# A change to a kernel

A Trainium2 kernel in raw Bass. Each change is traced through the code before it is run; then its result is given, and at the end why.

## The inputs

From the reference program:

~~~python
D_MODEL = 1024
BATCH = 1
SEQ = 256
DEPTH = 2
GRID_W = 64
CTX_LEN = 256
D_MIX = D_MODEL
HEAD_DIM = 64
CONV_CH = D_MIX // 4
CONV_K = 3
ATT_HEADS = D_MIX // 2 // HEAD_DIM
ATT_KV_HEADS = 2
ATT_GROUP = ATT_HEADS // ATT_KV_HEADS
WINDOW = 128
BLOCK = 128
GLA_HEADS = D_MIX // 4 // HEAD_DIM
GLA_DK = HEAD_DIM
GLA_DV = HEAD_DIM
GLA_RANK = 16
GLA_NORMALIZER = 16.0
GLA_CHUNK = 32
D_FF = ((8 * D_MODEL + 3 * 256 - 1) // (3 * 256)) * 256
N_MOD = 6
ROPE_BASE = 10000.0
EPS = 1e-6
COL_SIZES = (CONV_CH, CONV_CH, CONV_CH,
             ATT_HEADS * HEAD_DIM, ATT_KV_HEADS * HEAD_DIM, ATT_KV_HEADS * HEAD_DIM,
             GLA_HEADS * GLA_DK, GLA_HEADS * GLA_DK, GLA_HEADS * GLA_DV, GLA_HEADS * GLA_DV,
             2 * GLA_RANK)
N_IN = sum(COL_SIZES)
COL_SPLITS = tuple(int(v) for v in np.cumsum(COL_SIZES)[:-1])
N_MEM = 256
MLSTM_HEADS = 4
MLSTM_HEAD_DIM = D_MODEL // 16
MLSTM_WIDTH = MLSTM_HEADS * MLSTM_HEAD_DIM
MLSTM_CHUNK = 64
MLSTM_CONV = 4
def setup_inputs(seed=0):
    out = dict(first_inputs(seed))
    for name, value in second_inputs(seed + 1).items():
        if name != "x":
            out[name + "_2"] = value
    return out
def setup_inputs(seed=0):
    import zlib
    import numpy as np
    out = dict(_drawn_inputs(seed))
    spreads = {}
    factors = {'attn_sink': 3.886,
     'gla_norm_g': 3.989,
     'mlstm_b_i_2': 51.435,
     'conf_ln_b_2': 3.094,
     'norm_xattn_w_2': 3.54,
     'norm_final_w_2': 8.481,
     'mlstm_norm_w_2': 3.621}
    for name, (base, spread) in spreads.items():
        noise = np.random.default_rng([zlib.crc32(name.encode()), seed]).standard_normal(out[name].shape)
        drawn = base * np.exp(spread * noise) if base else spread * noise
        out[name] = __import__('jax').numpy.asarray(drawn.astype(out[name].dtype))
    for name, factor in factors.items():
        out[name] = (out[name] * factor).astype(out[name].dtype)
    return out
~~~

## The kernel

This version passes the check below. Parts that the changes do not touch are left out, as marked.

~~~python
from contextlib import ExitStack
import numpy as np
import concourse.bass as bass
from concourse import mybir
F32 = mybir.dt.float32
F32R = mybir.dt.float32r
U8 = mybir.dt.uint8
ALU = mybir.AluOpType
ACT = mybir.ActivationFunctionType
AX = mybir.AxisListType
P = 128
D = 1024
KT = D // P
T = 256
# ... lines 15 to 22 left out
SLOTS = 6
SPLITS = 3
# ... lines 25 to 34 left out
    at, n = {}, 0
    for layer in range(DEPTH):
# ... lines 37 to 39 left out
    for layer in range(DEPTH):
# ... lines 41 to 44 left out
        at[name, 0] = (n, n + width)
# ... lines 46 to 54 left out
LEVELS = 7
# ... lines 56 to 68 left out
    at = [n for n, kind in enumerate(kinds) if kind == "split"]
    return at[s] if s < len(at) else s - len(at) + len(kinds)
def build(nc, A, y_out):
    with ExitStack() as ctx:
# ... lines 73 to 87 left out
        Z = sb("Z", [P, FT * 2 * T])
# ... lines 89 to 110 left out
        def const(name, lo=0, hi=None):
            a, b = CONST[name]
            return cst[:, a + lo:(b if hi is None else a + hi)]
        def v(name, layer=0, lo=0, hi=None):
# ... lines 115 to 117 left out
        def sem(name):
            if name not in sems:
                sems[name] = ctx.enter_context(nc.semaphore(name))
            return sems[name]
        def await_next(e, name, n=1):
            k = seen[e.engine, name] = seen.get((e.engine, name), 0) + n
            e.wait_ge(sem(name), k)
        def base(e, name):
            return seen.get((e.engine, name), 0)
        def advance(e, name, n):
            seen[e.engine, name] = base(e, name) + n
# ... lines 129 to 142 left out
        def piece_slot(pe, it=0):
# ... lines 144 to 153 left out
        def split_ahead(e, who, more=1, it=0, upto=None):
            wanted[who] = wanted.get(who, AHEAD) + more
            end = wanted[who] if upto is None else min(wanted[who], upto)
            for s in range(splits.get(who, 0), end):
                n = split_place(s)
                raw, hi, lo = ring[:, n % SLOTS, :], ring_hi[:, s % SPLITS, :], ring_lo[:, n % SLOTS, :]
                if who == "act":
# ... lines 161 to 163 left out
                    e.activation(hi, raw, ACT.Copy).then_inc(sem("piece_rounded"), 1)
                else:
                    e.wait_ge(sem("piece_rounded"), s + 1 + it * LOOP)
                    e.tensor_tensor(lo, raw, hi.bitcast(F32), ALU.subtract).then_inc(sem("piece_split"), 1)
            splits[who] = end
        def mm(pe, *args, last_of=None, **kw):
            ins = pe.matmul(*args, **kw)
            if last_of:
                ins.then_inc(sem(last_of), 1)
            elif stream["release"]:
                ins.then_inc(sem("piece_used"), 1)
                stream["release"] = False
            return ins
# ... lines 177 to 180 left out
        def pe_products(pe, groups, ready, who=None, late=None, at=range(4), inside=lambda k: None, before=lambda g: None,
# ... lines 182 to 185 left out
            def term(g, k):
                terms, rows_, n, _, _ = groups[g]
                stationary, moving = terms[k]
                hi, lo = weights[g]
# ... lines 190 to 218 left out
        def take_products(e, me, groups, who=None, between=lambda g: None, upto=None, at=range(4)):
            for g, (_, rows_, n, evs, held) in enumerate(groups):
# ... lines 221 to 227 left out
                for ev in evs:
                    if ev[0] == "copy":
                        _, out, scale, a, b = ev
# ... lines 231 to 255 left out
        def copy(out, n, scale=1.0):
            return [("copy", out, scale, 0, n)]
        def feature_major(outs, a, b, scale=1.0, rows_=P):
# ... lines 259 to 291 left out
        def dve_sum_squares(dve, k, n0, n1, last, gained=False):
            dve.wait_ge(sem("squared"), base(dve, "squared") + k + 1)
# ... lines 294 to 300 left out
        def act_square_residual(n):
            def step(act, g):
                if g == 0:
                    act.preload_act_table_set("natural_log")
                for k in {3: (0, 1), 5: (2, 3), 7: (4, 5, 6, 7)}.get(g, ()):
                    act.wait_ge(sem("product_out_dve"), base(act, "product_out_dve") - g + k)
# ... lines 307 to 315 left out
        def act_rms(act, b, n0, n1, tile=0):
# ... lines 317 to 319 left out
            act.activation(rs, rs, ACT.Exp, scale=-0.5).then_inc(sem("inverse_rms"), 1)
        def act_apply_tile(act, segments, k):
            await_next(act, "normed")
            for a, b, gain, shift, rs in segments:
                hi, z = a_hi[:, k, a:b], hT[:, k, a:b]
# ... lines 325 to 333 left out
        def dve_rest_tile(dve, segments, k, ready):
            await_next(dve, "h_rounded")
            for a, b, gain, shift, rs in segments:
                hi, lo, z = a_hi[:, k, a:b].bitcast(F32), h_lo[:, k, a:b], hT[:, k, a:b]
# ... lines 338 to 370 left out
        def act_last_norm(act, pre):
# ... lines 372 to 378 left out
            act.activation(rs_last, rs_last, ACT.Exp, scale=-0.5).then_inc(sem("inverse_rms"), 1)
# ... lines 380 to 386 left out
        def act_split_mix(act, tiles, n):
            for k in tiles:
                act.activation(a_hi[:, k, 0:n], mixT[:, k, 0:n], ACT.Copy).then_inc(sem("mix_rounded"), 1)
        def dve_split_mix(dve, tiles, n):
            for k in tiles:
                await_next(dve, "mix_rounded")
                dve.tensor_tensor(mix_lo[:, k, 0:n], mixT[:, k, 0:n], a_hi[:, k, 0:n].bitcast(F32),
                                  ALU.subtract).then_inc(sem("mix_split"), 1)
# ... lines 395 to 463 left out
        def act_ffn(act, run, off, gains=None, between=lambda f: None, down_step=lambda j: None):
            act.preload_act_table_set("silu_and_others")
            for f in range(FT + 1):
                if f < FT:
# ... lines 468 to 471 left out
                    act.activation(up_rests(f), up_parts(run, f)[1], ACT.Copy).then_inc(sem("up_rest"), 1)
                if f >= 1:
                    act.wait_ge(sem("hidden_full"), run * FT + f)
                    act.activation(hid(f - 1, 0), hid(f - 1, 1, Z), ACT.Copy).then_inc(sem("hidden_rounded"), 1)
# ... lines 476 to 536 left out
        def pe_attention(pe, pairs, between=lambda i: None):
# ... lines 538 to 540 left out
            for i in range(n + MIX):
# ... lines 542 to 568 left out
                if i >= MIX:
# ... lines 570 to 577 left out
                    for b, e in turns:
                        rows_, at = p["place"][e]
# ... lines 580 to 587 left out
        def act_attention(act, pairs, between=lambda i: None):
            n = len(pairs)
            nm, td, mx, sk = (base(act, x) for x in ("neg_max", "turned", "mixed", "sink_put"))
            for i in range(n + MIX):
                if i < n:
# ... lines 593 to 596 left out
                    for e in range(2):
                        neg = cols(i, NEG_MAX)[:, e:e + 1]
                        if p["apart"]:
                            s = s_buf(p, i, e)[:, 0:p["nk"]]
                            act.activation(s, s, ACT.Exp, bias=neg).then_inc(sem("exps"), 1)
# ... lines 602 to 607 left out
                if 0 <= i - TURN < n:
# ... lines 609 to 611 left out
                    for e in range(2):
                        act.wait_ge(sem("turned"), td + 2 * j + e + 1)
                        act.activation(pt_buf(p, j, e)[:, 0:p["nk"]], bank[2 + e][:, 0:p["nk"]], ACT.Copy)\
                           .then_inc(sem("probs_turned"), 1)
                if i >= MIX:
                    p, j = pairs[i - MIX], i - MIX
                    act.wait_ge(sem("mixed"), mx + j + 1)
                    act.activation(p["out"], bank[4 + j % 2][:, 0:p["out"].shape[-1]], ACT.Copy)\
                       .then_inc(sem("heads_out"), 1)
                between(i)
            advance(act, "neg_max", n)
            advance(act, "turned", 2 * n)
            advance(act, "mixed", n)
            if pairs[0]["sinks"]:
                advance(act, "sink_put", 2 * n)
        def dve_attention(dve, pairs, between=lambda i: None):
            n = len(pairs)
            so, ex, td = (base(dve, x) for x in ("scores", "exps", "turned"))
# ... lines 630 to 670 left out
            advance(dve, "scores", 2 * n)
            advance(dve, "exps", 2 * n)
            advance(dve, "turned", 2 * n)
        def pool_sinks(pool, pairs, after):
            for other in ("pe", "act", "dve"):
                pool.wait_ge(sem(f"phase_{other}"), after)
            td = base(pool, "turned")
# ... lines 678 to 683 left out
            advance(pool, "turned", 2 * len(pairs))
# ... lines 685 to 687 left out
        def act_log_sigmoid(act, t):
            await_next(act, "neg_abs")
            link(act, act.activation(t, t, ACT.Exp))
            act.activation(t, t, ACT.Ln, bias=1.0).then_inc(sem("log1p"), 1)
        def b1_groups(layer):
# ... lines 693 to 699 left out
            for terms, rows_, width, _, held in feature_major([None], 0, 2 * T):
                g.append((terms, rows_, width, [("rows", lrT(d), 32 * d, 32 * d + 16) for d in range(2)], held))
# ... lines 702 to 704 left out
            for out, (terms, rows_, width, _, held) in zip((zt(15), zt(16)), feature_major([None, None], 0, n)):
                g.append((terms, rows_, width, [("function", out, ACT.Silu)], held))
# ... lines 707 to 722 left out
        def pe_mod_piece(pe, m):
# ... lines 724 to 730 left out
            for k in range(KT):
                q = slice(k % 4 * 32, k % 4 * 32 + 32)
# ... lines 733 to 739 left out
        def act_mod_rows(act, m):
            act.wait_ge(sem("mod_sums"), m + 1)
            act.activation(mod_row(m), rows_bank(m), ACT.Copy).then_inc(sem("mod_rows"), 1)
# ... lines 743 to 753 left out
        def pe_mod_add(pe, layer, b, m):
            ms = gathered(layer, b)
            w = whole_slot(pe)
            for k in range(KT):
                q = slice(k % 4 * 32, k % 4 * 32 + 32)
# ... lines 759 to 762 left out
        def act_rows_sum(act, layer, b):
            act.wait_ge(sem("mod_sums"), EARLY + 2 * layer + b + 1)
            act.activation(rows_m[:, b, :], rows_sum(b), ACT.Copy).then_inc(sem("mod_rows"), 1)
# ... lines 766 to 770 left out
        def dve_mod_take(dve, b, first, m0, m1):
            layer, p = divmod(m0, MOD_PIECES)
            n = m1 - m0
            for u in range(2):
                ins = dve.tensor_tensor(modT[:, layer, 2 * p + u:2 * (p + n):2, :],
                                        columns_of(b)[:, 32 * u + 2 * (m0 - first):32 * u + 2 * (m1 - first)]
                                        .rearrange("p (j s) -> p j s", s=2),
                                        v("b_mod", layer)[:, 2 * p + u:2 * (p + n):2].unsqueeze(2).to_broadcast([P, n, 2]),
                                        ALU.add)
            link(dve, ins)
            for i, name in ((0, "norm1"), (1, "norm2")):
                lo = 8 + 24 * i
                if 2 * p <= lo < 2 * (p + n):
                    ins = dve.scalar_tensor_tensor(a1[:, layer, i, :, :], modT[:, layer, lo:lo + 8, :], 1.0,
                                                   v(name, layer).unsqueeze(2).to_broadcast([P, KT, 2]),
# ... lines 786 to 825 left out
        def dve_first_take(dve, k):
            link(dve, dve.tensor_tensor(modT[:, 0, 0:16, :].rearrange("p (u k) s -> p u k s", u=2)[:, :, k, :],
                                        column_sums(k).rearrange("p (u s) -> p u s", s=2),
                                        v("b_mod", 0, 0, 16).rearrange("p (u k) -> p u k", u=2)[:, :, k:k + 1]
                                        .to_broadcast([P, 2, 2]), ALU.add))
            link(dve, dve.scalar_tensor_tensor(a1[:, 0, 0, k, :], modT[:, 0, 8 + k, :], 1.0,
                                               v("norm1", 0, k, k + 1).to_broadcast([P, 2]), ALU.add, ALU.mult))
        def dve_first(dve):
# ... lines 834 to 838 left out
            advance(dve, "squared", KT)
# ... lines 840 to 850 left out
        def dve_level_masks(dve):
            dve.wait_ge(sem("rest_in"), 48)
            dve.tensor_copy(lvl_mask[:, :, :].rearrange("p l n -> p (l n)"), Z[:, 20 * 2 * T:20 * 2 * T + LEVELS * P])
# ... lines 854 to 866 left out
        def b1_segment(layer, which, s, tile=0):
# ... lines 868 to 873 left out
        def pe_context_mean(pe):
            pe.wait_ge(sem("squared"), base(pe, "squared") + 5)
# ... lines 876 to 888 left out
        def pe_in_steps(pe, layer):
            def step(g):
                if g == GATES_IN:
                    pe_gla_gates(pe, layer)
                if g == TURNS:
# ... lines 894 to 897 left out
                    for t in range(4):
                        ins = pe.transpose(bank[7][:, t * P:(t + 1) * P], Zt[:, 18, t * P:(t + 1) * P], const("ident"))
# ... lines 900 to 905 left out
        def act_in_steps(act, layer):
            def step(g):
                if g in (GATES_IN + 1, GATES_IN + 2):
                    act_log_sigmoid(act, Z[:, 1024 * (g - GATES_IN - 1):1024 * (g - GATES_IN)])
                if g == TURNS + 1:
                    await_next(act, "values_turned")
                    act.activation(tok[:, :].rearrange("p (t n) -> p t n", t=4)[:, :, 0:P],
                                   bank[7].rearrange("p (t n) -> p t n", t=4), ACT.Copy).then_inc(sem("values_taken"), 1)
# ... lines 914 to 952 left out
        HALVES = (slice(0, HD), slice(HD, P))
        def b1_pairs(layer):
            pairs = []
            for s in range(2 if layer == 0 else 1):
                for t in range(4):
                    for q in range(TT):
                        at = slice(s * T + q * P, s * T + (q + 1) * P)
# ... lines 960 to 966 left out
                        pairs.append(dict(apart=None, nk=nk, mask=mask, init=sinks, sinks=sinks,
# ... lines 968 to 970 left out
                            place=[(r, slice(0, P)) for r in HALVES], out=mixT[:, 2 + t, at]))
            return pairs
        gB = [Zt[:, 18 + 2 * d:20 + 2 * d, :] for d in range(2)]
        gG = mixflat[:, 1024:3072].rearrange("p (t c) -> p t c", t=4)
        keys_at, queries_at = (Z[:, i * 1024:(i + 1) * 1024].rearrange("p (c n) -> p c n", c=2) for i in range(2))
        gE = [Z[:, (2 + i) * 1024:(3 + i) * 1024].rearrange("p (c n) -> p c n", c=2) for i in range(2)]
# ... lines 977 to 983 left out
        GQ, GK = Zt[:, 11:13, :], Zt[:, 13:15, :]
# ... lines 985 to 987 left out
        def pe_gla_gates(pe, layer):
            for t in range(4):
                for d in range(2):
                    ps = bank[4 + 2 * d + t // 2][:, (t % 2) * 256:(t % 2 + 1) * 256]
                    at = slice(32 * d, 32 * d + 17)
# ... lines 993 to 1004 left out
        def act_gla_decays(act):
            for d in range(2):
                for c in range(2):
                    await_next(act, "decays")
                    link(act, act.activation(gB[d][:, c, :], bank[4 + 2 * d + c][:, :], ACT.Copy))
                    edge = slice(P - 1, 512, P) if d == 0 else slice(0, 512, P)
                    act.activation(gD[:, d, :, c], gB[d][:, c, edge], ACT.Exp)
# ... lines 1012 to 1027 left out
        def gla_level(l, buf, n):
            h = 1 << l
            x = buf[:, :, 0:n].rearrange("p c (b u h) -> p c b u h", u=2, h=h)
            return x[:, :, :, 0, :], x[:, :, :, 1, :]
        def gram(t, h):
            return bank[2 * (t % 3) + h % 2][:, (2 * (t // 3) + h // 2) * P:(2 * (t // 3) + h // 2 + 1) * P]
        def grams(t):
            half = t // 3 * 2 * P
            return psum[:, 2 * (t % 3):2 * (t % 3) + 2, half:half + 2 * P].rearrange("p u (v n) -> p u v n", v=2)
        def by_bank(t):
            return gA[:, t].rearrange("p (v u) n -> p u v n", v=2)
        def in_level(layer, l):
            n = len(IN_LEVELS[layer])
            return IN_LEVELS[layer][l * n // 6:(l + 1) * n // 6] if l < 6 else ()
        def pe_gla_levels(pe, layer):
            tiles = range(4 if layer == 0 else 2)
            rd = base(pe, "gram_read")
            for t in tiles:
                if t == 3:
                    pe.wait_ge(sem("gram_read"), rd + 1)
                for h in range(4):
                    r = slice((h % 2) * HD, (h % 2 + 1) * HD)
                    mm(pe, gram(t, h), GK[r, h // 2, t * P:(t + 1) * P],
# ... lines 1051 to 1084 stand in the diff
                if l in (4, 5):
                    d = l - 4
                    for i, t in enumerate(KEY_TILES[d]):
                        edge = t * P + (P - 1 if d == 0 else 0)
                        for c in range(2):
# ... lines 1090 to 1095 stand in the diff
            def decay(l):
                h = 1 << l
                for d in range(2):
                    lo, hi = gla_level(l, gB[d], n)
                    e_lo, e_hi = gla_level(l, gE[d], n)
                    m = lo[:, :, :, h - 1:h] if d == 0 else hi[:, :, :, 0:1]
                    mb = m.to_broadcast([P, 2, n // (2 * h), h])
                    a, b, ea, eb = (hi, lo, e_hi, e_lo) if d == 0 else (lo, hi, e_lo, e_hi)
                    dve.tensor_tensor(ea, a, mb, ALU.subtract)
                    dve.tensor_tensor(eb, mb, b, ALU.subtract).then_inc(sem("level_decay"), 1)
            def scaled(l):
                q, k, keys, queries = (gla_level(l, x, n) for x in (GQ, GK, keys_at, queries_at))
                e = [gla_level(l, gE[d], n) for d in range(2)]
                await_next(dve, "level_exp", 2)
                for half in range(2):
                    dve.tensor_tensor(keys[half], k[half], e[half][half], ALU.mult)
                    ins = dve.tensor_tensor(queries[half], q[half], e[1 - half][half], ALU.mult)
# ... lines 1113 to 1127 stand in the diff
                else:
                    await_next(dve, "key_exp", 2)
                    for out, t0, t1 in ((gK[:, 0, :, 1:3, :], 2, 4), (gK[:, 1, :, :, :], 1, 4), (gK[:, 0, :, 0:1, :], 0, 1)):
                        k = GK[:, :, t0 * P:t1 * P].rearrange("p c (s n) -> p c s n", n=P)
# ... lines 1132 to 1143 stand in the diff
                   .then_inc(sem("queries_decayed"), 1)
            heads, levels = IN_HEADS[layer], IN_LEVELS[layer]
            await_next(dve, "mod_columns", 2)
            dve_mod_take(dve, 0, heads.start, heads.start, heads.stop)
            if layer == 0:
                dve_mod_take(dve, 1, levels.start, levels.start, MOD_PIECES)
                dve_mod_take(dve, 1, levels.start, MOD_PIECES, levels.stop)
            else:
                dve_mod_take(dve, 1, levels.start, levels.start, levels.stop)
# ... lines 1153 to 1156 left out
        def pe_gla_out(pe, layer):
            outs = (0, 1, 2, 3) if layer == 0 else (0, 1)
            def turn(b):
                await_next(pe, "keys_decayed")
                for j in (2 * b, 2 * b + 1):
                    d, t = STEPS[j]
                    for c in range(2):
                        ins = pe.transpose(kv(j)[:, c * P:(c + 1) * P], gK[:, d, c, KEY_TILES[d].index(t), :],
                                           const("ident"))
# ... lines 1166 to 1189 left out
            first = base(pe, "state_first")
            own = base(pe, "state")
            uses = [(i, d) for i in range(3) for d in range(2) if ORDER[d][i + 1] in outs]
            for i, d in uses:
# ... lines 1194 to 1196 left out
                else:
                    pe.wait_ge(sem("state"), own + 2 * (i - 1) + d + 1)
                for c in range(2):
                    for r in range(2):
                        rr = slice(r * HD, (r + 1) * HD)
# ... lines 1202 to 1204 left out
            advance(pe, "state_first", 2)
            advance(pe, "state", 4)
        def act_gla_out(act, layer):
            split_ahead(act, "act", 0)
            for b in range(3):
                await_next(act, "keys_turned")
                act.activation(gKt[:, 2 * b:2 * b + 2, :].rearrange("p j n -> p (j n)"), bank[4 + b][:, :], ACT.Copy)\
                   .then_inc(sem("keys_copied"), 1)
            for d in range(2):
                await_next(act, "state_step")
                act.activation(gS[:, state(d, 0), :, :].rearrange("p c n -> p (c n)"), kv(2 * d), ACT.Copy)\
                   .then_inc(sem("state_first"), 1)
            advance(act, "state_step", 1)
# ... lines 1218 to 1248 left out
        def act_gla_norm(act, layer):
# ... lines 1250 to 1258 left out
            for c in range(2):
                act.activation(gR[:, c, 0:n], gR[:, c, 0:n], ACT.Exp, scale=-0.5).then_inc(sem("head_rms"), 1)
            for c in range(2):
                await_next(act, "head_normed")
                act_split_mix(act, (6 + c,), n)
# ... lines 1264 to 1293 left out
        def pe_x_first_mean(pe):
            sq = base(pe, "squared")
# ... lines 1296 to 1301 left out
        def pe_context_last_mean(pe):
            sq = base(pe, "squared")
# ... lines 1304 to 1308 left out
            advance(pe, "squared", KT + 2)
        def act_x_first_squares(act, g):
            if g == 0:
                act.preload_act_table_set("natural_log")
            for k in {3: (0, 1), 5: (2, 3), 7: (4, 5, 6, 7)}.get(g, ()):
                act.wait_ge(sem("product_out_dve"), base(act, "product_out_dve") - g + k)
                act_square(act, k, 0, 2 * T if k < 6 else T)
        def act_x_first_norm(act):
            act_rms(act, 5, 0, T)
            for k in range(KT):
                act_apply_tile(act, [b1_segment(0, 1, 0)], k)
                if k == 4:
                    for tile in (6, 7):
                        act.wait_ge(sem("product_out_dve"), base(act, "product_out_dve") - 7 + tile)
# ... lines 1323 to 1326 left out
        def dve_x_first_norm(dve, rest):
            advance(dve, "squared", KT + 2)
# ... lines 1329 to 1369 left out
        def b2_groups(layer):
            g = feature_major([z2(8), z2(9)], 0, T)
            g += feature_major([z2(6), z2(7)], 0, T)
            for c in range(2):
                terms, rows_, n, _, held = g[c]
                g[c] = (terms, rows_, n, [("function", z2(8 + c), ACT.Sigmoid)], held)
                terms, rows_, n, _, held = g[2 + c]
                g[2 + c] = (terms, rows_, n, [("gated", CP[:, c, 30:30 + T], z2(8 + c), act_outs[layer] + c + 1)], held)
# ... lines 1378 to 1381 left out
            for out, (terms, rows_, n, _, held) in zip((z2(4), z2(5)), feature_major([None, None], 0, T)):
                g.append((terms, rows_, n, [("function", out, ACT.Sigmoid)], held))
# ... lines 1384 to 1423 left out
        def act_mixer(act, layer):
            def step(g):
# ... lines 1426 to 1436 left out
                if g == VARS:
                    await_next(act, "head_mean_square")
                    link(act, act.activation(rms2(0), bank[7][:, 0:T], ACT.Ln, bias=EPS, scale=4.0))
                    act.activation(rms2(0), rms2(0), ACT.Exp, scale=-0.5).then_inc(sem("head_rms"), 1)
# ... lines 1441 to 1451 left out
        def dve_mixer(dve, layer):
            z, t = SG[:, :, 4:16], sc[:, 0:24].rearrange("p (t c) -> p t c", t=2)
            def step(g):
# ... lines 1455 to 1461 left out
                if g == 3:
                    gated_outs[layer] = base(dve, "product_in_dve")
# ... lines 1464 to 1474 left out
                if g == GATES:
                    dve.wait_ge(sem("product_out_act"), act_outs[layer] + 8)
                    bias = v("gate_b", layer).unsqueeze(1).to_broadcast([P, 2, 16])
# ... lines 1478 to 1480 left out
                if g == GATES + 2:
                    await_next(dve, "log1p")
                    dve.tensor_tensor(z, z, t, ALU.subtract).then_inc(sem("log_f"), 1)
# ... lines 1484 to 1507 left out
        def dve_decay_columns(dve, j):
# ... lines 1509 to 1513 left out
            dve.scalar_tensor_tensor(BH[:, j, 0:P], const("ident"), i[0], BH[:, j, 0:P], ALU.mult, ALU.add)
            dve.scalar_tensor_tensor(BH[:, j, 256:384], const("ident"), i[1], BH[:, j, 256:384], ALU.mult, ALU.add)
# ... lines 1516 to 1521 left out
        def fox_pairs():
            pairs = []
            for c in range(4):
                for q in range(TT):
                    nk, at = (q + 1) * P, slice(q * P, (q + 1) * P)
                    pairs.append(dict(apart=None, nk=nk, mask=causal(q), init=[3 * NEG] * 2, sinks=None,
# ... lines 1528 to 1530 left out
                        place=[(r, slice(0, P)) for r in HALVES], out=mixT[:, 4 + c, at]))
            return pairs
        def mlstm_pairs():
            pairs = []
            for c in range(2):
                for q in range(TT):
                    nk, at = (q + 1) * P, slice(q * P, (q + 1) * P)
                    pairs.append(dict(nk=nk, mask=causal(q), init=[FC[:, q, 2 * c + e:2 * c + e + 1] for e in range(2)],
# ... lines 1539 to 1541 left out
                        place=[(r, slice(0, P)) for r in HALVES], out=Zt[:, 6 + c, at]))
            return pairs
        def act_mix_step(act, layer):
            def step(i):
                if i < 2:
                    act.wait_ge(sem("conv_ready"), 2 * layer + i + 1)
                    act_split_mix(act, (2 + i,), T)
                c = (i - 5) // 2
                if i % 2 == 1 and 0 <= c < 4:
                    act.wait_ge(sem("heads_out"), heads_before[layer] + 2 * c + 2)
                    act_split_mix(act, (4 + c,), T)
# ... lines 1553 to 1570 left out
        def act_m_norm(act, layer):
# ... lines 1572 to 1576 left out
            act.activation(both, both, ACT.Exp, scale=-0.5).then_inc(sem("head_rms"), 1)
            for c in range(2):
                await_next(act, "head_normed")
                act_split_mix(act, (c,), T)
# ... lines 1581 to 1641 left out
        def dve_router(dve):
# ... lines 1643 to 1667 left out
            dve.tensor_tensor(GT[:, :, 0:N_EXP], EX[:, :, :], TOP[:, :, :].to_broadcast([P, 2, N_EXP]), ALU.mult)
# ... lines 1669 to 1676 left out
            for t in range(2):
                for d in range(2):
                    await_next(dve, "turned_rounded")
                    at = slice(d * 512, (d + 1) * 512)
                    dve.tensor_tensor(g_tok[2 + t][:, at], bank[4 + 2 * t + d][:, :], g_tok[t][:, at].bitcast(F32),
                                      ALU.subtract)
            phase_end(dve)
        def act_router(act):
            await_next(act, "logits_below_max")
            act.activation(EX[:, :, :], EX[:, :, :], ACT.Exp).then_inc(sem("logits_exp"), 1)
            for t in range(2):
                for d in range(2):
                    await_next(act, "h_turned")
                    act.activation(g_tok[t][:, d * 512:(d + 1) * 512], bank[4 + 2 * t + d][:, :], ACT.Copy)\
                       .then_inc(sem("turned_rounded"), 1)
            phase_end(act)
        def pe_router(pe):
            for t in range(2):
                for k in range(KT):
                    out = bank[4 + 2 * t + k // 4][:, (k % 4) * P:(k % 4 + 1) * P]
                    for part in range(2):
                        mm(pe, out, h(part, k, t * P, (t + 1) * P).bitcast(F32), const("ident"), start=part == 0,
# ... lines 1699 to 1707 left out
        def pe_scatter(pe, pre, s, i, blocks):
            pe.wait_ge(sem(pre + "_y_split"), s * 2 + 2)
            for b in blocks:
# ... lines 1711 to 1717 left out
        def dve_add_scattered(dve, pre, s, blocks):
            for b in blocks:
# ... lines 1720 to 1723 left out
        def pe_gather(pe, pre, r, pair):
# ... lines 1725 to 1734 left out
            for t in range(2):
                pe.transpose(bank[3][:, t * P:(t + 1) * P], select[:, t, u, :].bitcast(F32), const("ident"))
# ... lines 1737 to 1739 left out
        def act_gather(act, pre, r, i, pair):
            if pair is not None:
                for half in range(2):
                    act.wait_ge(sem(pre + "_gathered"), pair * 2 + half + 1)
                    act.activation(g_part[0][:, half * 1024:(half + 1) * 1024], g_sums[half], ACT.Copy)\
                       .then_inc(sem(pre + "_slots_rounded"), 1)
            act.wait_ge(sem(pre + "_gates_turned"), r + 1)
            act.activation(place_t[i], bank[3][:, 0:T], ACT.Copy)
            act.activation(gate_slot[i], bank[3][:, T:T + 2], ACT.Copy).then_inc(sem(pre + "_gates_placed"), 1)
# ... lines 1749 to 1755 left out
        def dve_gather(dve, pre, pair):
            for half in range(2):
                dve.wait_ge(sem(pre + "_slots_rounded"), pair * 2 + half + 1)
                at = slice(half * 1024, (half + 1) * 1024)
                dve.tensor_tensor(g_part[1][:, at], g_sums[half], g_part[0][:, at].bitcast(F32), ALU.subtract)\
                   .then_inc(sem(pre + "_slots_split"), 1)
        def pe_expert(pe, pre, r, i, it, pair):
            def turn(j):
# ... lines 1764 to 1768 left out
                for c in range(2):
                    ins = pe.transpose(bank[2 + j % 2][:, c * P:(c + 1) * P], hid_tok[j % 2][:, c * P:(c + 1) * P],
                                       const("ident"))
# ... lines 1772 to 1809 left out
        def act_expert(act, pre, r, i, it, pair):
            for j in range(PAIRS + 1):
# ... lines 1812 to 1821 left out
                if j >= 1:
                    act.wait_ge(sem(pre + "_turned"), r * PAIRS + j)
                    out = Zr[:, (j - 1) * 4 * P:j * 4 * P].rearrange("p (c u n) -> p c u n", c=2, u=2)[:, :, 0, :]
                    act.activation(out, bank[2 + (j - 1) % 2][:, 0:T].rearrange("p (c n) -> p c n", c=2), ACT.Copy)\
                       .then_inc(sem(pre + "_rounded"), 1)
            for j in range(PAIRS):
                if j:
                    split_ahead(act, "act", it=it)
                if j == PAIRS // 2 + 1:
                    act.wait_ge(sem(pre + "_down"), r * 2 + 1)
                    act.wait_ge(sem(pre + "_gates_placed"), r + 1)
                    act.activation(y_part[0][:, 0:512], bank[4], ACT.Copy, scale=gate_slot[i][:, 0:1])\
# ... lines 1834 to 1836 left out
            act.activation(y_part[0][:, 512:1024], bank[5], ACT.Copy, scale=gate_slot[i][:, 0:1])\
               .then_inc(sem(pre + "_y_rounded"), 1)
        def dve_expert(dve, pre, r, i, it, pair, following):
            for j in range(PAIRS + 1):
# ... lines 1841 to 1851 left out
                if j >= 1:
                    dve.wait_ge(sem(pre + "_rounded"), r * PAIRS + j)
                    parts = Zr[:, (j - 1) * 4 * P:j * 4 * P].rearrange("p (c u n) -> p c u n", c=2, u=2)
                    dve.tensor_tensor(parts[:, :, 1, :], bank[2 + (j - 1) % 2][:, 0:T].rearrange("p (c n) -> p c n", c=2),
                                      parts[:, :, 0, :].bitcast(F32), ALU.subtract).then_inc(sem(pre + "_hidden"), 1)
# ... lines 1857 to 1868 left out
        def dve_split_y(dve, pre, r, i, half):
            at = slice(half * 512, (half + 1) * 512)
            dve.wait_ge(sem(pre + "_y_rounded"), r * 2 + half + 1)
            dve.scalar_tensor_tensor(y_part[1][:, at], bank[4 + half], gate_slot[i][:, 0:1], y_part[0][:, at].bitcast(F32),
                                     ALU.mult, ALU.subtract).then_inc(sem(pre + "_y_split"), 1)
# ... lines 1874 to 1899 left out
        def dve_experts(dve, pre, first):
# ... lines 1901 to 1903 left out
            dve_select(dve, pre, (slice(0, 1), slice(1, 2)), True)
# ... lines 1905 to 1910 left out
            else:
                for r in range(N_EXP):
                    dve_expert(dve, pre, r, r % 2, 0, r // 2, [slice(r + 1 + u, r + 2 + u) for u in range(2)])
# ... lines 1914 to 1925 left out
        def act_two_norms(act):
# ... lines 1927 to 1929 left out
            act.activation(rs_two, rs_two, ACT.Exp, scale=-0.5).then_inc(sem("inverse_rms"), 1)
# ... lines 1931 to 1945 left out
        def act_mem_root(act, f):
# ... lines 1947 to 1951 left out
            if f == MEM_ROOT:
                await_next(act, "mean_square")
                link(act, act.activation(rs_mem, bank[4][:, 0:T], ACT.Ln, bias=EPS))
                act.activation(rs_mem, rs_mem, ACT.Exp, scale=-0.5).then_inc(sem("inverse_rms"), 1)
# ... lines 1956 to 1971 left out
        def act_split_mem(act, layer, tiles):
            for k in tiles:
                act.wait_ge(sem("mem_normed"), k + 1)
                act.activation(a_hi[:, k, T:2 * T], xT[:, k, T:2 * T], ACT.Copy, scale=v("norm_mem", layer, k, k + 1))\
                   .then_inc(sem("mem_rounded"), 1)
        def dve_split_mem(dve, layer, tiles):
            for k in tiles:
                await_next(dve, "mem_rounded")
                dve.scalar_tensor_tensor(h_lo[:, k, T:2 * T], xT[:, k, T:2 * T], v("norm_mem", layer, k, k + 1),
                                         a_hi[:, k, T:2 * T].bitcast(F32), ALU.mult, ALU.subtract)\
# ... lines 1982 to 1993 left out
        def _(sp):
# ... lines 1995 to 2008 left out
            for n in range(SLOTS, 2 * SLOTS):
                sp.wait_ge(sem("piece_used"), n - SLOTS + 1)
                load(n, n % SLOTS)
                if n == SLOTS:
                    sp.dma_start(cst[:, N_FIRST:N_CONST], A["constants"][:, N_FIRST:N_CONST]).then_inc(sem("rest_in"), 16)
                    sp.dma_start(Z[:, 20 * 2 * T:20 * 2 * T + LEVELS * P], A["level_masks"]).then_inc(sem("rest_in"), 16)
# ... lines 2015 to 2032 left out
            for half in range(2):
                sp.wait_ge(sem("y_ready"), half + 1)
                tiles = slice(4 * half, 4 * half + 4)
# ... lines 2036 to 2038 left out
        def _(pe):
# ... lines 2040 to 2064 left out
            for layer in range(DEPTH):
# ... lines 2066 to 2073 left out
                heads_before[layer] = base(pe, "heads_out")
                pe_attention(pe, fox_pairs() + mlstm_pairs())
                pe.wait_ge(sem("neg_max"), base(pe, "neg_max"))
                pe.wait_ge(sem("scores_read"), base(pe, "scores_read"))
# ... lines 2078 to 2101 left out
        @block.scalar
        def _(act):
            for layer in range(DEPTH):
                n = 2 * T if layer == 0 else T
                if layer == 0:
                    act_first(act)
                else:
                    act_rms(act, 4, T, 2 * T)
                in_outs[layer] = base(act, "product_in_act")
                later = act_later_half(act, b1_segment(1, 0, 1), 0) if layer else lambda g: None
# ... lines 2112 to 2117 stand in the diff
                act_gla_out(act, layer)
                act_gla_norm(act, layer)
                if layer == 0:
                    take_products(act, "act", out_groups_x_first(), "dve", lambda g: act_x_first_squares(act, g))
                    act_x_first_norm(act)
                    act_ffn(act, 0, 0, between=lambda f: act_context_step(act, f))
                else:
                    square = act_square_residual(n)
                    take_products(act, "act", out_groups(range(KT), n, gate_gain(layer, 0), 2), "dve",
                                  lambda g: square(act, g), at=OUT_BANKS)
# ... lines 2128 to 2134 left out
            for layer in range(DEPTH):
# ... lines 2136 to 2144 left out
                act_outs[layer] = base(act, "product_in_act")
# ... lines 2146 to 2160 left out
                act_split_mix(act, range(4), T)
# ... lines 2162 to 2184 left out
        def _(dve):
            for layer in range(DEPTH):
                n = 2 * T if layer == 0 else T
                if layer == 0:
                    dve_first(dve)
                else:
                    await_next(dve, "inverse_rms")
                dve.memset(lr_ones, 1.0)
                later = dve_later_half(dve, b1_segment(1, 0, 1), 0) if layer else lambda g: None
# ... lines 2194 to 2199 stand in the diff
                dve_gla_out(dve, layer)
                dve_gla_norm(dve, layer)
                if layer == 0:
                    groups = out_groups_x_first()
                    take_products(dve, "dve", groups[0:9], "dve", lambda g: dve_x_first_sums(dve, g), at=SPLIT_BANKS)
                    dve_x_first_norm(dve, groups[9:])
                    dve_ffn(dve, 0, 0, lambda q: gate_gain(0, 1)(q, 0), KT, between=lambda f: dve_context_step(dve, f))
                else:
                    total = dve_sum_residual(n)
# ... lines 2209 to 2282 left out
def constants():
    r = np.arange(P)
    c = {}
    c["ident"] = np.eye(P)
# ... lines 2287 to 2302 left out
    after = np.where(r[None, :] >= r[:, None], 0.0, NEG)
# ... lines 2304 to 2314 left out
    lv = np.zeros((P, LEVELS, P), np.float32)
    s, q = r[:, None], r[None, :]
    for l in range(LEVELS):
# ... lines 2318 to 2425 left out
~~~

## The check

Each version is built for the chip and then run in the instruction-level simulator with its race detector on. The run must end, and the outputs must be finite and agree with the reference within bounds. A version can fail by a data race, a semaphore race, a deadlock, NaN or inf, wrong values, a read of memory that it has not written, or a refusal by the build. The simulator fills memory that was never written with NaN and refuses most reads of bytes that still belong to an earlier tile.

## Change 1, to the kernel above

~~~diff
--- before.py
+++ after.py
@@ -1051,34 +1051,63 @@
                        GQ[r, h // 2, t * P:(t + 1) * P], start=True, stop=True,
                        last_of="grams" if h == 3 else None)
             nt = len(tiles)
+            blocks = base(pe, "gram_blocks")
             for l in range(LEVELS):
                 await_next(pe, "level")
                 for t in tiles:
-                    if t == 3:
-                        pe.wait_ge(sem("gram_read"), rd + (l + 1) * nt + 1)
-                    else:
-                        pe.wait_ge(sem("gram_read"), rd + l * nt + (nt if t == 0 else t + 1))
+                    if l == 6 and t == 1:
+                        pe.wait_ge(sem("gram_blocks"), blocks + 1)
+                    elif t == 3:
+                        pe.wait_ge(sem("gram_read"), rd + (l + 1) * nt + (1 if l < 6 else 0))
+                    elif t == 0:
+                        pe.wait_ge(sem("gram_read"), rd + l * nt + (nt if l < 6 else nt - 1))
+                    elif l < 6:
+                        pe.wait_ge(sem("gram_read"), rd + l * nt + t + 1)
                     for h in range(4):
                         r = slice((h % 2) * HD, (h % 2 + 1) * HD)
                         at = slice(t * P, (t + 1) * P)
-                        mm(pe, gram(t, h), keys_at[r, h // 2, at], queries_at[r, h // 2, at], start=True, stop=True,
+                        mm(pe, gram(t, h), (keys_at if l else GK)[r, h // 2, at], queries_at[r, h // 2, at], start=True, stop=True,
                            last_of="grams" if h == 3 else None)
                 for m in in_level(layer, l):
                     pe_mod_add(pe, layer, 1, m)
             pe_columns_of(pe, layer, 1)
-            advance(pe, "gram_read", nt * (1 + LEVELS))
+            advance(pe, "gram_read", nt * (1 + LEVELS) - 2)
+            await_next(pe, "gram_blocks", 2)
             pe.wait_ge(sem("gram_read"), base(pe, "gram_read"))
+        BY_BLOCKS = (5, 6)
+        def dve_first_decay(dve, layer):
+            n = 2 * T if layer == 0 else T
+            lo, hi = zip(*(gla_level(0, gB[d], n) for d in range(2)))
+            e_lo, e_hi = gla_level(0, gE[0], n)
+            dve.tensor_tensor(e_hi, hi[0], lo[0], ALU.subtract)
+            dve.tensor_tensor(e_lo, lo[1], hi[1], ALU.subtract).then_inc(sem("level_decay"), 1)
+        def act_first_exp(act, layer):
+            n = 2 * T if layer == 0 else T
+            await_next(act, "level_decay")
+            act.activation(gE[0][:, :, 0:n], gE[0][:, :, 0:n], ACT.Exp).then_inc(sem("level_exp"), 1)
+        def act_gram_blocks(act, l, t):
+            h = 1 << l
+            for lo in range(0, P, 2 * h):
+                a, b = slice(lo, lo + h), slice(lo + h, lo + 2 * h)
+                for rows_, cols_ in ((a, b), (b, a)):
+                    ins = act.activation(by_bank(t)[rows_, :, :, cols_], grams(t)[rows_, :, :, cols_], ACT.Copy)
+            ins.then_inc(sem("gram_blocks"), 1)
         def act_gla_levels(act, layer):
             n = 2 * T if layer == 0 else T
-            for l in range(LEVELS):
+            nt = n // P
+            gr = base(act, "grams")
+            for t in range(nt):
+                act.wait_ge(sem("grams"), gr + t + 1)
+                act.activation(by_bank(t), grams(t), ACT.Copy, scale=2.0).then_inc(sem("gram_read"), 1)
+            for l in range(1, LEVELS):
                 for d in range(2):
                     await_next(act, "level_decay")
                     e = gE[d][:, :, 0:n]
                     act.activation(e, e, ACT.Exp).then_inc(sem("level_exp"), 1)
                 if l == 6:
                     act_rows_sum(act, layer, 1)
-                if l < 3:
-                    act_split_mix(act, (2 * l, 2 * l + 1), n)
+                if l < 4:
+                    act_split_mix(act, (2 * l - 2, 2 * l - 1), n)
                 if l in (3, 4):
                     d = l - 3
                     act.activation(gQ[:, d, :, 0:n], gB[d][:, :, 0:n], ACT.Exp).then_inc(sem("query_exp"), 1)
@@ -1090,6 +1119,10 @@
                             ins = act.activation(gK[:, d, c, i, :], gB[d][:, c, t * P:(t + 1) * P], ACT.Exp, scale=-1.0,
                                                  bias=gB[d][:, c, edge:edge + 1])
                     ins.then_inc(sem("key_exp"), 1)
+                if l in BY_BLOCKS:
+                    act.wait_ge(sem("grams"), gr + nt * (l + 1) + 2)
+                    act_gram_blocks(act, l, 1)
+            advance(act, "grams", nt * (1 + LEVELS))
         def dve_gla_levels(dve, layer):
             n = 2 * T if layer == 0 else T
             nt = n // P
@@ -1113,15 +1146,13 @@
                 ins.then_inc(sem("level"), 1)
             gr = base(dve, "grams")
             own = base(dve, "gram_read")
-            decay(0)
-            for t in range(nt):
-                dve.wait_ge(sem("grams"), gr + t + 1)
-                eye = const("ident").unsqueeze(1).to_broadcast([P, 2, P])
-                for u in range(2):
-                    ins = dve.scalar_tensor_tensor(by_bank(t)[:, u], grams(t)[:, u], 2.0, eye, ALU.mult, ALU.mult)
-                ins.then_inc(sem("gram_read"), 1)
             for l in range(LEVELS):
-                scaled(l)
+                if l == 0:
+                    await_next(dve, "level_exp")
+                    dve.tensor_tensor(queries_at[:, :, 0:n], GQ[:, :, 0:n], gE[0][:, :, 0:n], ALU.mult)\
+                       .then_inc(sem("level"), 1)
+                else:
+                    scaled(l)
                 await_next(dve, "level")
                 if l + 1 < LEVELS:
                     decay(l + 1)
@@ -1132,12 +1163,14 @@
                         dve.tensor_tensor(out, out, k, ALU.mult).then_inc(sem("keys_decayed"), 1)
                 mask = lvl_mask[:, l, :].unsqueeze(1).unsqueeze(1).to_broadcast([P, 2, 2, P])
                 for t in range(nt):
+                    if l in BY_BLOCKS and t == 1:
+                        continue
                     dve.wait_ge(sem("grams"), gr + nt * (l + 1) + t + 1)
-                    dve.wait_ge(sem("gram_read"), own + nt * l + t + 1)
+                    dve.wait_ge(sem("gram_read"), own + (nt * l + t + 1 if l < 6 else 7 * nt - 1))
                     dve.copy_predicated(by_bank(t), mask, grams(t))\
                        .then_inc(sem("gram_read"), 1)
             advance(dve, "grams", nt * (1 + LEVELS))
-            advance(dve, "gram_read", nt * (1 + LEVELS))
+            advance(dve, "gram_read", nt * (1 + LEVELS) - 2)
             await_next(dve, "query_exp", 2)
             for d in range(2):
                 dve.tensor_tensor(gQ[:, d, :, 0:n], gQ[:, d, :, 0:n], GQ[:, :, 0:n], ALU.mult)\
@@ -2112,6 +2145,7 @@
                 steps = act_in_steps(act, layer)
                 take_products(act, "act", b1_groups(layer), B1_WHO, lambda g: (later(g), steps(g)), FIRST_SPLITS[layer])
                 phase_end(act)
+                act_first_exp(act, layer)
                 act_attention(act, b1_pairs(layer), act_mod_heads(act, layer))
                 phase_end(act)
                 act_gla_levels(act, layer)
@@ -2194,6 +2228,7 @@
                 steps = dve_in_steps(dve, layer)
                 take_products(dve, "dve", b1_groups(layer), B1_WHO, lambda g: (later(g), steps(g)), FIRST_SPLITS[layer])
                 phase_end(dve)
+                dve_first_decay(dve, layer)
                 dve_attention(dve, b1_pairs(layer))
                 phase_end(dve)
                 dve_gla_levels(dve, layer)
~~~

### Trace

**1. Hunks in order.**
- `pe_gla_levels`: new waits on `gram_read`, a new semaphore `gram_blocks`, stationary operand `GK` at level 0, and an end count of `nt * (1 + LEVELS) - 2`.
- New `dve_first_decay`, `act_first_exp` and `act_gram_blocks`. They touch `gE[0]` (`Z` columns 2048 to 3071), `gB`, `by_bank`, `grams`, `level_decay` and `level_exp`.
- `act_gla_levels`: the diagonal copy moves to ACT with `scale=2.0`, levels run from 1, and mix splits move from l = 0..2 to 1..3. At l = 5 and 6 ACT handles tile 1.
- `dve_gla_levels`: the diagonal loop and `decay(0)` go, level 0 becomes one multiply, and tile 1 is skipped at l = 5 and 6.
- The ACT and DVE main bodies call the first decay and first exp between `phase_end` and attention.

**2. Is the level 0 arithmetic the same?** In the old `decay(0)`, h = 1. For d = 0, `m` is `lo`, so `e_hi = hi - lo` and `e_lo = 0`. For d = 1, `m` is `hi`, so `e_lo = lo - hi` and `e_hi = 0`. The old `scaled(0)` took keys from `e[half][half]`, both exp(0) = 1, so keys equalled `GK`. Queries took `e[1][0]` (`lo1 - hi1`) and `e[0][1]` (`hi0 - lo0`). The new code puts `hi[0] - lo[0]` in `e_hi` and `lo[1] - hi[1]` in `e_lo` of one buffer, and `zip(*...)` indexes by d. The product is the same.

**3. Dropping the identity.** ACT now stores 2 × gram over all of `by_bank(t)`, off-diagonals included. Levels 0 to 6 split a 128 block by highest differing bit, so their pairs cover every off-diagonal element, provided the mask holds both directions. The mask lines are left out, but queries and keys are both formed for both halves. Diagonal elements get 2 × gram either way. The stale off-diagonals are finite and are all overwritten.

**4. `level_decay` and `level_exp` counts.** DVE gives 1 from `dve_first_decay` and 2 for each of levels 1 to 6. ACT awaits 1, then 2 for each of `range(1, LEVELS)`. ACT gives 1 + 12 `level_exp`; DVE awaits 1, then 2 in each of six `scaled`. These are balanced, and `level` still gets one increment per level.

**5. `gram_read` now has two incrementers. Can a wait be met by the wrong one?** Layer 0 has nt = 4. The diagonal t = 3 waits rd + 1, and only ACT can have incremented by then, because DVE must first see `grams` at gr + 5. PE level 0, t = 0 waits rd + 4, and again only ACT's four can supply it. DVE's first copy waits for that level's gram, hence comes after all four ACT increments. At l = 0, t = 1 DVE waits own + 2; numerically ACT's first plus DVE's own would do, but the chain through `grams` has already ordered all of ACT's. The increments are therefore ordered: ACT first, then DVE.

**6. PE counts for levels 1, 5 and 6.** At l = 1, t = 0 waits rd + 8: ACT 4 plus DVE level 0's 4. At l = 5, t = 0 waits rd + 24 = 4 + 20, and t = 3 waits rd + 25, which is DVE's t = 0 at l = 5. DVE then adds tiles 2 and 3, giving 27. At l = 6, t = 0 waits 24 + 3 = 27, so banks 0 and 1 are free of tile 3. Tile 1 waits `blocks + 1`, so banks 2 and 3 are free of ACT. Tile 2 has no wait, but 27 already includes DVE's read of tile 2. Tile 3 waits 28, DVE's l = 6, t = 0. The end is 4 + 28 - 2 = 30 = 32 - 2.

Layer 1, nt = 2: l = 5, t = 0 waits 12; DVE then reaches 13; l = 6, t = 0 waits 12 + 1 = 13; the end is 14 = 16 - 2. `gram_blocks` gets two per layer, and `await_next(pe, "gram_blocks", 2)` moves the base to match.

**7. DVE waits at l = 5 and 6.** At l = 5, t = 2 it waits own + 23, already past. At l = 6 it waits own + 7nt - 1 = 27, exactly the total after its own l = 5 copies, so it is reachable and no deadlock follows.

**8. Banks under ACT and DVE at once.** The PSUM page says that two engines on the same bank and quadrant at once raise a collision. Tile 1 is in banks 2 and 3; tiles 0 and 3 are in 0 and 1; tile 2 is in 4 and 5. At l = 5 and 6 `act_gram_blocks` reads only banks 2 and 3 while DVE reads the others. `pe_mod_add` banks are left out, but their use does not change.

**9. Order on `by_bank(1)`.** DVE's `copy_predicated` at l = 4, t = 1 is counted in the 24 that PE awaits before any l = 5 gram. ACT waits `gr + nt * (l + 1) + 2` = gr + 26, tile 1 of l = 5. After this DVE never touches that tile. ACT's two levels write disjoint blocks. The final reader on PE follows `gram_blocks` at 2.

**10. A wait removed with the skip.** DVE's `grams` waits also protected `queries_at` and `keys_at` from being rewritten under PE. In layer 0 tile 3's wait (gr + 28) still covers it. In layer 1 at l = 5, DVE waits only gr + 13, tile 0, and then `scaled(6)` rewrites tile 1's columns. May PE still be reading tile 1? `scaled(6)` begins with `await_next(dve, "level_exp", 2)`, and ACT gives those only in its l = 6 iteration, after its l = 5 wait for gr + 14. ACT's queue is FIFO, so tile 1's matmuls are complete. Closed by that wait.

**11. Deadlock over ACT's new waits.** At l = 5 ACT has already issued both exps and `key_exp` before waiting for tile 1. PE needs `level` of l = 5, from DVE's `scaled(5)`, which needs only those exps. DVE's `decay(6)` precedes its l = 5 copies. At l = 6 `act_rows_sum` waits for sums PE makes by l = 5, and PE's t = 3 there needs DVE's t = 0. The chain moves.

**12. Operands.** `act_gram_blocks` at l = 5 uses partition starts 0, 32, 64 and 96 with 32 rows; at l = 6, 0 and 64. Free shapes are 2 × 2 × 32 and 2 × 2 × 64, three free dims, the same dims as `copy_predicated`. ACT may read PSUM and write SBUF. Copy, the function used, is filler in every table set. Output and input start on the same partitions.

**13. The early `gE[0]`.** `dve_first_decay` reads `gB` and writes tiles 4 and 5 of `Z` before attention, where formerly both happened after it. Is `gB` written by then? `act_gla_decays` fills it from banks 4 to 7, of which attention reuses 4 and 5 (`bank[4 + j % 2]`). That points to the input phase, before `phase_end`; its call and the body of `phase_end` are left out. Do attention's buffers or a Pool step use tiles 4 and 5? Those placements are left out too. Only `gE[0]` is written early; `gE[1]`, tiles 6 and 7, waits until after attention, where `decay(1)` writes it. No printed line conflicts.

**14. Mix splits one level later.** Tiles 4 and 5 are now rounded at l = 3, in code before `query_exp` of that iteration. The order on ACT is otherwise the same, and the DVE levels loop has no `mix_rounded` wait.

**15. Weighing.** All counts balance in both layers, banks are kept apart, and the dropped DVE wait is replaced through ACT. The riskiest access is DVE's `scaled(6)` in layer 1, closed by `await_next(dve, "level_exp", 2)`. The early use of `gE[0]` and `gB` rests on unseen lines; a data race there is the main remaining danger. The forecast is a pass.

Verdict before the run: it passes the check (chance of passing: 80 in 100).

### Result

The version passed the check. It also gave the right result on a Trainium2 chip.

## Why change 1 passed

A near version failed with a semaphore race:

~~~text
SemaphoreRace: PE (I-1690) waits for semaphore $153 gram_read >= 26, which can be met by DVE (I-22638) (incremented it to 25), Activation (I-17614) (incremented it to 26) and also by DVE (I-22638) (incremented it to 25), DVE (I-22641) (incremented it to 27): on hardware the wait may pass after either.
~~~

From that version to this one:

~~~diff
--- before.py
+++ after.py
@@ -1052,11 +1052,16 @@
                        last_of="grams" if h == 3 else None)
             nt = len(tiles)
+            blocks = base(pe, "gram_blocks")
             for l in range(LEVELS):
                 await_next(pe, "level")
                 for t in tiles:
-                    if t == 3:
-                        pe.wait_ge(sem("gram_read"), rd + (l + 1) * nt + (2 if l in BY_BLOCKS else 1))
-                    else:
-                        pe.wait_ge(sem("gram_read"), rd + l * nt + (nt if t == 0 else t + 1))
+                    if l == 6 and t == 1:
+                        pe.wait_ge(sem("gram_blocks"), blocks + 1)
+                    elif t == 3:
+                        pe.wait_ge(sem("gram_read"), rd + (l + 1) * nt + (1 if l < 6 else 0))
+                    elif t == 0:
+                        pe.wait_ge(sem("gram_read"), rd + l * nt + (nt if l < 6 else nt - 1))
+                    elif l < 6:
+                        pe.wait_ge(sem("gram_read"), rd + l * nt + t + 1)
                     for h in range(4):
                         r = slice((h % 2) * HD, (h % 2 + 1) * HD)
@@ -1067,5 +1072,6 @@
                     pe_mod_add(pe, layer, 1, m)
             pe_columns_of(pe, layer, 1)
-            advance(pe, "gram_read", nt * (1 + LEVELS))
+            advance(pe, "gram_read", nt * (1 + LEVELS) - 2)
+            await_next(pe, "gram_blocks", 2)
             pe.wait_ge(sem("gram_read"), base(pe, "gram_read"))
         BY_BLOCKS = (5, 6)
@@ -1086,5 +1092,5 @@
                 for rows_, cols_ in ((a, b), (b, a)):
                     ins = act.activation(by_bank(t)[rows_, :, :, cols_], grams(t)[rows_, :, :, cols_], ACT.Copy)
-            ins.then_inc(sem("gram_read"), 1)
+            ins.then_inc(sem("gram_blocks"), 1)
         def act_gla_levels(act, layer):
             n = 2 * T if layer == 0 else T
@@ -1161,9 +1167,9 @@
                         continue
                     dve.wait_ge(sem("grams"), gr + nt * (l + 1) + t + 1)
-                    dve.wait_ge(sem("gram_read"), own + nt * l + t + 1)
+                    dve.wait_ge(sem("gram_read"), own + (nt * l + t + 1 if l < 6 else 7 * nt - 1))
                     dve.copy_predicated(by_bank(t), mask, grams(t))\
                        .then_inc(sem("gram_read"), 1)
             advance(dve, "grams", nt * (1 + LEVELS))
-            advance(dve, "gram_read", nt * (1 + LEVELS))
+            advance(dve, "gram_read", nt * (1 + LEVELS) - 2)
             await_next(dve, "query_exp", 2)
             for d in range(2):
~~~

The place most easily broken is `gram_read` once ACT takes tile 1 at l = 5 and 6, because DVE and ACT would then increment one semaphore with nothing ordering them.

The near version did that: `act_gram_blocks` ended in `ins.then_inc(sem("gram_read"), 1)`. In layer 0 the count is 24 before l = 5 (4 diagonals and 5 levels of 4). DVE's tile 0 makes 25; ACT's tile 1 and DVE's tile 2 may then come in either order, since DVE's wait there, `own + nt * l + t + 1` = 23, has already passed. PE's wait for tile 3, 24 + 2 = 26, matches the message: DVE then ACT, or two DVE copies. The rule behind the message is that, where every increment is 1, an increment which a wait does not count must be ordered after that wait or after the increments that it counts.

Either set includes DVE's tile 0, whose banks 0 and 1 tile 3 shares, so likely this wait alone would not harm a chip; not run.

Here ACT increments `gram_blocks`. PE waits 25 at l = 5, tile 3, which only DVE can supply, and `blocks + 1` for tile 1 at l = 6. The diagonal still mixes ACT and DVE on `gram_read`, but DVE's first copy waits for `gr + nt + 1` grams, and PE makes that gram only after all ACT diagonals are counted.

The trace in hindsight. The forecast was right. Steps 5 and 6 decided it: ACT's diagonal increments all precede DVE's, and the later ACT work counts on `gram_blocks`. Recounted, PE's waits of 24, 25, 27 and 28 and end counts of 30 and 14 hold. Step 10 also closed a risk which the near version's message does not mention. Step 13 rested on left-out lines about `gB` and attention's buffers; the pass, in the simulator and on the chip, settles that for this run. Step 3 left the mask lines open, and the right result settles them. Step 11 assumed the order of the sums without their lines.

To carry over. When part of a loop's PSUM reads moves to a second engine, check whether both engines' increments reach one semaphore unordered, and recount each wait, skipped tile and end count if a separate semaphore is used.
